# A change to a kernel

A Trainium2 kernel in Tile for eight cores. Each change is traced through the code before it is run; then its result is given, and at the end why.

## The inputs

From the reference program:

~~~python
D_MODEL = 2048
BATCH = 1
SEQ = 256
DEPTH = 1
HEAD_DIM = 128
N_HEADS = D_MODEL // HEAD_DIM
N_HEADS_SB = N_HEADS // 2
N_HEADS_DIL = N_HEADS - N_HEADS_SB
D_SB = N_HEADS_SB * HEAD_DIM
D_DIL = N_HEADS_DIL * HEAD_DIM
QKV_WIDTH = 3 * (D_SB + D_DIL)
DILATED_BRANCHES = ((128, 1), (512, 4), (2048, 16))
QUERY_BLOCK = 128
D_FF = 5504
CONV_WIDTH = 3
ROPE_THETA = 10000.0
RMS_EPS = 1e-6
kernel_name = 'hybrid_stickbreaking_dilated_convffn_layer'
_drawn_inputs = setup_float32
def setup_float32(seed: int = 0) -> dict:
    key = jax.random.key(0)
    ks = jax.random.split(key, 16)
    f32 = jnp.float32
    def gain(k, n):
        return 1.0 + 0.05 * jax.random.normal(k, (DEPTH, n), f32)
    return {
        'x': jax.random.normal(ks[0], (BATCH, SEQ, D_MODEL), f32),
        'pre_mix_gain': gain(ks[1], D_MODEL),
        'post_mix_gain': gain(ks[2], D_MODEL),
        'pre_ffn_gain': gain(ks[3], D_MODEL),
        'post_ffn_gain': gain(ks[4], D_MODEL),
        'w_in': jax.random.normal(ks[5], (DEPTH, D_MODEL, QKV_WIDTH), f32) * D_MODEL ** -0.5,
        'sb_out_gain': gain(ks[6], D_SB),
        'dil_out_gain': gain(ks[7], D_DIL),
        'w_out': jax.random.normal(ks[8], (DEPTH, D_SB + D_DIL, D_MODEL), f32) * (D_SB + D_DIL) ** -0.5,
        'w_up': jax.random.normal(ks[9], (DEPTH, D_MODEL, 2 * D_FF), f32) * D_MODEL ** -0.5,
        'conv_w': jax.random.normal(ks[10], (DEPTH, CONV_WIDTH, 2 * D_FF), f32) * CONV_WIDTH ** -0.5,
        'conv_b': 0.02 * jax.random.normal(ks[11], (DEPTH, 2 * D_FF), f32),
        'w_down': jax.random.normal(ks[12], (DEPTH, D_FF, D_MODEL), f32) * D_FF ** -0.5,
    }
def setup_float32(seed=0):
    import zlib
    import numpy as np
    out = dict(_drawn_inputs(seed))
    spreads = {}
    factors = {'conv_b': 3.435}
    for name, (base, spread) in spreads.items():
        noise = np.random.default_rng([zlib.crc32(name.encode()), seed]).standard_normal(out[name].shape)
        drawn = base * np.exp(spread * noise) if base else spread * noise
        out[name] = __import__('jax').numpy.asarray(drawn.astype(out[name].dtype))
    for name, factor in factors.items():
        out[name] = (out[name] * factor).astype(out[name].dtype)
    return out
def setup_inputs():
    return {k: jnp.asarray(v).astype(jnp.bfloat16) for k, v in setup_float32(0).items()}
~~~

## The kernel

This version passes the check below.

~~~python
import math
import numpy as np
import concourse.bass as bass
from concourse import mybir
BF = mybir.dt.bfloat16
F32 = mybir.dt.float32
I32 = mybir.dt.int32
ACT = mybir.ActivationFunctionType
ALU = mybir.AluOpType
AX = mybir.AxisListType
D = 2048
FF = 5504
FL = FF // 8
EPS = 1e-6
NEG = -1e30
CORES = ("core_a", "core_b", "hbm")
def input_shard_spec():
    return {
        "w_out": (None, None, CORES),
        "w_down": (None, None, CORES),
    }
def _bf16(a):
    import ml_dtypes
    return np.asarray(a, dtype=np.float32).astype(ml_dtypes.bfloat16)
def _constants():
    i = np.arange(128)
    kk, qq = i[:, None], i[None, :]
    def dil_count(d):
        ok = d >= 0
        return (ok & (d <= 128)).astype(int) + (ok & (d % 4 == 0)) + (ok & (d % 16 == 0))
    hi = np.zeros((2, 128, 2, 128), np.float32)
    lo = np.zeros((2, 128, 2, 128), np.float32)
    for b, d in enumerate([qq + 128 - kk, qq - kk]):
        hi[0, :, b] = np.where(d > 0, 0.0, NEG)
        c = dil_count(d)
        lg = np.where(c > 0, np.log(np.maximum(c, 1)), NEG).astype(np.float32)
        h = _bf16(lg).astype(np.float32)
        hi[1, :, b] = h
        lo[1, :, b] = np.where(c > 0, lg - h, 0.0)
    tri = np.where(kk >= qq, -1.0, 0.0)
    ones = np.ones((128, 1), np.float32)
    inv = 10000.0 ** (-np.arange(0, 128, 2, dtype=np.float32) / np.float32(128))
    ang = np.arange(256, dtype=np.float32)[None, :] * inv.astype(np.float32)[:, None]
    cos = np.concatenate([np.cos(ang), np.cos(ang)], 0)
    sin = np.concatenate([np.sin(ang), np.sin(ang)], 0)
    rot = np.zeros((128, 128), np.float32)
    for d in range(64):
        rot[d + 64, d] = -1.0
        rot[d, d + 64] = 1.0
    s = 128.0 ** -0.25
    per = []
    for t in range(2):
        sb, dl = float(t == 0), float(t == 1)
        per.append(np.concatenate([
            (cos if t else np.ones_like(cos)) * s, (sin if t else np.zeros_like(sin)) * s, rot, ones * sb, ones * dl,
            hi[t].reshape(128, 256), lo[t].reshape(128, 256), tri * sb,
        ], 1))
    per = np.stack([per[r // 4] for r in range(8)])
    return _bf16(per), _bf16(np.eye(128))
def kernel(tc, ins, outs):
    nc = tc.nc
    out = outs[0]
    per_np, eye_np = _constants()
    per_d = nc.inline_tensor(per_np, name="per_core_tables")
    eye_d = nc.inline_tensor(eye_np, name="eye_table")
    WP = per_np.shape[2]
    sp, dve, act, pe, pool = nc.sync, nc.vector, nc.scalar, nc.tensor, nc.gpsimd
    from contextlib import ExitStack
    with ExitStack() as st:
        sb = st.enter_context(tc.sbuf_pool(name="sb", bufs=1))
        ps = st.enter_context(tc.psum_pool(name="ps", bufs=1))
        def T(shape, dt, name, tag=None):
            return sb.tile(shape, dt, name=name, **({"tag": tag} if tag else {}))
        def PS(shape, dt, name, bank):
            return ps.tile(shape, dt, name=name, tag=f"bank{bank}")
        HV = range(2)
        og = [T([128, 2, 8, 128], BF, f"og{h}") for h in HV]
        mg = [T([128, 8, 256], BF, f"mg{h}") for h in HV]
        sg1 = [T([8, 128], F32, f"sga{h}") for h in HV]
        sg2 = [T([8, 256], F32, f"sgb{h}") for h in HV]
        yg = [[T([128, 8, 256], BF, f"yg{h}{p}") for p in range(3)] for h in HV]
        fg = [T([128, 8, 256], BF, f"fg{h}") for h in HV]
        tg = [T([128, 8, 2], F32, f"tg{h}") for h in HV]
        xg = [b[:].rearrange("p i r t -> p (i r t)").rearrange("p (r c) -> p r c", r=8) for b in og]
        shared_bufs = og + mg + sg1 + sg2 + yg[0] + yg[1] + fg + tg
        cc = st.enter_context(tc.collective(
            replica_groups=[list(range(8))], shared_outs=[b[:] for b in shared_bufs], sems=len(shared_bufs) + 6))
        sems = iter(cc.sems)
        def gather(dst, mine, rows=False):
            dst = dst[:]
            s = next(sems)
            inc = cc.remote_dma_broadcast_einops(dst, mine, remote_sem=s,
                                                 repeat="R p f -> S (R p) f" if rows else "R p f -> S p R f")
            trigger = cc.last_trigger
            cc.wait_inc(s, inc, acquire=[dst])
            return trigger
        eye = T([128, 128], BF, "eye")
        rowsA = T([40, 128], BF, "rowsA")
        act.dma_start(out=eye[:], in_=eye_d[:, :])
        act.dma_start(out=rowsA[0:16, :], in_=ins["pre_mix_gain"].rearrange("o (k p) -> (o k) p", p=128))
        act.dma_start(out=rowsA[16:32, :], in_=ins["pre_ffn_gain"].rearrange("o (k p) -> (o k) p", p=128))
        act.preload_act_table_set("natural_log_exp_and_others")
        x = ins["x"][0]
        xs = T([128, 2, 2048], BF, "xs", tag="xs")
        for c in range(4):
            sp.dma_start(out=xs[:, :, c * 512:(c + 1) * 512], in_=x.rearrange("(h p) c -> p h c", p=128)[:, :, c * 512:(c + 1) * 512])
        pid = sp.partition_id()
        c256 = pid * 256
        w_in = ins["w_in"][0].rearrange("(k p) c -> p k c", p=128)
        woff = (pid % 4) * 256 + (pid // 4) * 3072
        hoff = (pid % 4) * 256
        win = [T([128, 4, 3, 256], BF, f"win{k}", tag=f"w{k}") for k in range(4)]
        def load_win(kc, g):
            return sp.dma_start(out=win[kc][:, :, g, :], in_=w_in[:, kc * 4:kc * 4 + 4, bass.ds(woff + g * 1024, 256)])
        tab = T([128, WP], BF, "tab")
        per_r = per_d[bass.ds(pid, 1), :, :].rearrange("o p w -> (o p) w")
        for kc in range(4):
            for g in range(2):
                load_win(kc, g)
        sp.dma_start(out=tab[:, 0:642], in_=per_r[:, 0:642])
        load_win(0, 2)
        sp.dma_start(out=tab[:, 642:], in_=per_r[:, 642:])
        bulk = [load_win(kc, 2) for kc in range(1, 4)]
        for row, name, off in ((32, "post_mix_gain", c256), (34, "pre_ffn_gain", c256), (36, "sb_out_gain", hoff), (38, "dil_out_gain", hoff)):
            sp.dma_start(out=rowsA[row:row + 2, :], in_=ins[name][:, bass.ds(off, 256)].rearrange("o (k p) -> (o k) p", p=128))
        xo = T([128, 2, 256], BF, "xo")
        bulk.append(sp.dma_start(out=xo[:], in_=x.rearrange("(h p) c -> p h c", p=128)[:, :, bass.ds(c256, 256)]))
        def sync_after(i, j, why):
            tc.add_manual_dep(i.ins, j.ins.name, mybir.DependencyInfo(mybir.DependencyClass.Sync, mybir.DependencyReason.DATA), reason=why)
        def paced(depth=5, **kw):
            i = sp.dma_start(**kw)
            if len(bulk) >= depth:
                sync_after(i, bulk[-depth], "pace bulk loads")
            bulk.append(i)
            return i
        wo = T([128, 16, 256], BF, "wo", tag="xs")
        w_o = ins["w_out"][0].rearrange("(k p) c -> p k c", p=128)
        for i in range(4):
            paced(out=wo[:, i * 4:i * 4 + 4], in_=w_o[:, i * 4:i * 4 + 4])
        g3b = T([128, 256], BF, "g3b")
        sp.dma_start(out=g3b[:], in_=ins["post_ffn_gain"][:, bass.ds(c256, 256)].to_broadcast([128, 256]))
        rowsB = T([8, FL], BF, "rowsB")
        cw, cb = ins["conv_w"][0], ins["conv_b"]
        fo = pid * FL
        for g in range(2):
            o = fo + g * FF
            sp.dma_start(out=rowsB[g * 4:g * 4 + 3, :], in_=cw[:, bass.ds(o, FL)])
            sp.dma_start(out=rowsB[g * 4 + 3:g * 4 + 4, :], in_=cb[:, bass.ds(o, FL)])
        w_up = ins["w_up"][0].rearrange("(k p) c -> p k c", p=128)
        wuA = [T([128, 8, 752], BF, f"wuA{i}") for i in range(2)]
        wuB = [T([128, 8, 624], BF, f"wuB{i}") for i in range(2)]
        w_up_loads = []
        for grp in (((wuA, 0, 0, 0, 320), (wuB, 0, 1, 0, 256)), ((wuB, 256, 0, 320, 688),), ((wuA, 320, 1, 256, 688),)):
            for i in range(2):
                for dst, o, g, a, b in grp:
                    for k0 in range(0, 8, 2):
                        w_up_loads.append(paced(out=dst[i][:, k0:k0 + 2, o:o + b - a], in_=w_up[:, i * 8 + k0:i * 8 + k0 + 2, bass.ds(fo + g * FF + a, b - a)]))
        wdt = [T([128, 12, 256], BF, f"wd{i}", tag=f"w{i}") for i in range(4)]
        w_dn = ins["w_down"][0].rearrange("(r f) c -> f r c", r=8)
        tiles = [(0, 128), (128, 256), (320, 448), (448, 576), (576, 688), (256, 320)]
        for j in range(6):
            a, b = tiles[j]
            for r in range(0, 8, 4):
                i, e = divmod(j * 8 + r, 12)
                paced(depth=2, out=wdt[i][0:b - a, e:e + 4, :], in_=w_dn[a:b, r:r + 4])
        def wup(k, g, j):
            a, b = tiles[j]
            if j == 5:
                return wuA[k // 8][:, k % 8, 256:384]
            if g == 0:
                return wuA[k // 8][:, k % 8, a:b] if b <= 320 else wuB[k // 8][:, k % 8, a - 64:b - 64]
            return wuB[k // 8][:, k % 8, a:b] if b <= 256 else wuA[k // 8][:, k % 8, a + 64:b + 64]
        cosT, sinT, rotm, flags = tab[:, 0:256], tab[:, 256:512], tab[:, 512:640], tab[:, 640:642]
        m_hi, m_lo, tri = tab[:, 642:898], tab[:, 898:1154], tab[:, 1154:1282]
        E = mybir.EngineType
        st.enter_context(tc.manual_schedule(engines={E.PE, E.DVE, E.Activation, E.Pool}))
        warm = T([128, 512], BF, "warm")
        dve.memset(warm[:], 0.0)
        eyef = T([128, 128], F32, "eyef")
        ones256 = T([128, 256], BF, "ones256")
        pool.memset(ones256[:], 1.0)
        epsc = T([128, 1], F32, "epsc")
        pool.memset(epsc[:], EPS)
        onesm = T([128, 128], BF, "onesm")
        pool.memset(onesm[:], 1.0 / 128.0)
        ones8 = T([8, 128], F32, "ones8")
        pool.memset(ones8[:], 1.0)
        usA = [T([128, 2, 130], F32, f"usA{j}") for j in range(6)]
        for j in range(6):
            pool.memset(usA[j][:, :, 0:2], 0.0)
        ys = [[T([128, 2, 128], BF, f"ys{h}{p}") for p in range(3)] for h in HV]
        for h in HV:
            pool.memset(ys[h][2][:], 0.0)
        pool.tensor_copy(eyef[:], eye[:])
        def keep_warm(n, bank):
            w = PS([128, 512], F32, "wps", bank)
            for _ in range(n):
                pe.matmul(w[:], lhsT=warm[:, 0:128], rhs=warm[:], start=True, stop=True)
        keep_warm(7, 3)
        gA = T([128, 40], F32, "gA")
        hT = T([128, 16, 256], BF, "hT", tag="hT")
        x2T = T([128, 16, 256], BF, "x2T", tag="x2T")
        sxp = T([128, 2, 4], F32, "sxp")
        junk = T([128, 512], BF, "junk")
        qk = [PS([128, 4, 128], F32, f"qk{h}", h) for h in HV]
        ptx = []
        def x2_chunk(q):
            for kk in range(4):
                k = q * 4 + kk
                if q < 2:
                    act.activation(x2T[:, k, :], ptx[q][:, kk, :], ACT.Copy, scale=gA[:, 16 + k:17 + k])
                else:
                    dve.tensor_scalar(out=x2T[:, k, :], in0=ptx[q][:, kk, :], scalar1=gA[:, 16 + k:17 + k], scalar2=None, op0=ALU.mult)
        for q in range(4):
            ptx.append(PS([128, 4, 256], BF, f"ptx{q}", 4 + q))
            for h in HV:
                for kk in range(4):
                    k = q * 4 + kk
                    pe.transpose(ptx[q][:, kk, h * 128:(h + 1) * 128], xs[:, h, k * 128:(k + 1) * 128], eye[:])
            if q == 0:
                pt = PS([128, 32], BF, "ptA", 2)
                pe.transpose(pt[:], rowsA[0:32, :], eye[0:32, 0:32])
                dve.tensor_copy(gA[:, 0:32], pt[:])
            for h in HV:
                act.activation(junk[:], xs[:, h, q * 512:(q + 1) * 512], ACT.Square, accum_out=sxp[:, h, q:q + 1])
            for kk in range(4):
                k = q * 4 + kk
                dve.tensor_scalar(out=hT[:, k, :], in0=ptx[q][:, kk, :], scalar1=gA[:, k:k + 1], scalar2=None, op0=ALU.mult)
        x2_chunk(0)
        def qk_mm(h, ks, gs=(0, 1)):
            for k in ks:
                for n in range(4):
                    i, g = divmod(n, 2)
                    if g not in gs:
                        continue
                    pe.matmul(qk[h][:, n, :], lhsT=win[k // 4][:, k % 4, g, i * 128:(i + 1) * 128], rhs=hT[:, k, h * 128:(h + 1) * 128],
                              start=(k == 0 and n == 0), stop=(k == 15 and n == 3))
        def v_mm(h, ks):
            for k in ks:
                pe.matmul(vp[h][:], lhsT=hT[:, k, h * 128:(h + 1) * 128], rhs=win[k // 4][:, k % 4, 2, :],
                          start=(k == 0), stop=(k == 15))
        sx = T([128, 2], F32, "sx")
        dve.reduce_sum(out=sx[:], in_=sxp[:], axis=AX.X)
        def rsqrt_mean(dst, src, tmp):
            act.activation(tmp, src, ACT.Ln, scale=1.0 / D, bias=epsc[:])
            return act.activation(dst, tmp, ACT.Exp, scale=-0.5)
        sxb = T([128, 256], F32, "sxb")
        r0b = T([128, 256], BF, "r0b")
        cosr = T([128, 256], BF, "cosr")
        sinr = T([128, 256], BF, "sinr")
        f32t = T([128, 256], F32, "f32t")
        keep_warm(3, 3)
        qk_mm(0, range(0, 4))
        qk_mm(1, range(0, 2))
        qk_mm(0, range(4, 8))
        spx = PS([128, 256], F32, "spx", 3)
        for h in HV:
            pe.matmul(spx[:, h * 128:(h + 1) * 128], lhsT=sx[:, h:h + 1].to_broadcast([128, 128]), rhs=eyef[:], start=True, stop=True)
        rsqrt_mean(r0b[:], spx[:], f32t[:])
        r0 = T([128, 2], F32, "r0")
        r0t = T([128, 2], F32, "r0t")
        qk_mm(0, range(8, 12))
        x2_chunk(1)
        x2_chunk(2)
        for g in range(2):
            qk_mm(0, range(12, 16), (g,))
        def each(name, shape, dt, tag=None):
            return [T(shape, dt, f"{name}{h}", tag=tag and f"{tag}{h}") for h in HV]
        q0, t1, t2 = each("q0_", [128, 4, 128], BF, "gl"), each("t1_", [128, 4, 128], BF, "ta"), each("t2_", [128, 4, 128], BF, "tb")
        qr = [T([128, 4, 128], BF, f"qr{h}") for h in HV]
        za, spl, P = ([T([128, 2, 1 + h, 128], dt, f"{n}{h}", tag=f"{n}{h}") for h in HV] for n, dt in (("za", F32), ("spl", BF), ("P", BF)))
        mx, dg, sq = each("mx", [128, 2], F32), each("dgm", [128, 2, 128], BF), each("sq", [128, 2, 2, 128], BF)
        d2, oT, vs = each("d2_", [128, 2, 128], F32), each("oT", [128, 2, 128], BF), each("vs", [128, 256], BF)
        TS = [slice(h * 128, (h + 1) * 128) for h in HV]
        isf = T([128, 2], F32, "isf")
        nall, ndil, dones, sones = (T([128, 128], BF, n) for n in ("nall", "ndil", "dones", "sones"))
        def bc(ap, n, at=1):
            shape = list(ap.shape)
            shape.insert(at, n)
            return ap.unsqueeze(at).to_broadcast(shape)
        def rope_a(h):
            act.activation(q0[h][:], qk[h][:], ACT.Copy)
            dve.tensor_tensor(out=t1[h][:], in0=q0[h][:], in1=bc(cosr[:, TS[h]], 4), op=ALU.mult)
        def rope_b(h, bank):
            rp = PS([128, 4, 128], F32, f"rp{h}", bank)
            pe.matmul(rp[:], lhsT=rotm, rhs=q0[h][:], start=True, stop=True)
            dve.tensor_tensor(out=t2[h][:], in0=rp[:], in1=bc(sinr[:, TS[h]], 4), op=ALU.mult)
            dve.tensor_tensor(out=qr[h][:], in0=t1[h][:], in1=t2[h][:], op=ALU.add)
        def scores(name, h, last, bank):
            t = PS([128, 2, 1 + h, 128], F32, f"{name}{h}", bank)
            a = 0 if h else 128
            for n, m in enumerate((m_hi, m_lo)):
                pe.matmul(t[:].rearrange("p i b q -> p i (b q)"), lhsT=eye[:], rhs=bc(m[:, a:256], 2), start=(n == 0), stop=False)
            for i in HV:
                for b in range(1 + h):
                    pe.matmul(t[:, i, b, :], lhsT=qr[b][:, 2 * i + 1, :], rhs=qr[h][:, 2 * i, :], start=False, stop=(last and i == 1 and b == h))
            return t
        def sp_a(h, z):
            act.activation(za[h][:], z[:], ACT.Abs)
            act.activation(za[h][:], za[h][:], ACT.Exp, scale=-1.0)
            act.activation(za[h][:], za[h][:], ACT.Ln, bias=1.0)
        def sp_b(h, z):
            dve.scalar_tensor_tensor(out=spl[h][:], in0=z[:], scalar=0.0, in1=za[h][:], op0=ALU.max, op1=ALU.add)
        def row_max(h, bank):
            t = PS([128, 2, 128 * (1 + h)], F32, f"zq{h}", bank)
            for b in range(1 + h):
                m = m_hi[:, 0:128] if b < h else m_hi[:, 128:256]
                pe.matmul(t[:, :, b * 128:(b + 1) * 128], lhsT=m, rhs=bc(eye[:], 2), start=(b == 0), stop=False)
            for i in HV:
                for b in range(1 + h):
                    pe.matmul(t[:, i, b * 128:(b + 1) * 128], lhsT=qr[h][:, 2 * i, :], rhs=qr[b][:, 2 * i + 1, :], start=False, stop=(i == 1 and b == h))
            return t
        def max_dg(h, t):
            dve.reduce_max(out=mx[h][:], in_=t[:], axis=AX.X)
            for i in HV:
                dve.tensor_scalar(out=dg[h][:, i, :], in0=eye[:], scalar1=mx[h][:, i:i + 1], scalar2=None, op0=ALU.mult)
        def probs(h, z2):
            pe.matmul(z2[:], lhsT=ndil[:], rhs=bc(dg[h][:], 1 + h, 2), start=False, stop=False)
            if h:
                pe.matmul(z2[:, :, 0, :], lhsT=nall[:], rhs=spl[h][:, :, 1, :], start=False, stop=False)
            pe.matmul(z2[:], lhsT=tri, rhs=spl[h][:], start=False, stop=True)
            act.activation(P[h][:], z2[:], ACT.Exp)
        def heads_a(h, bank, bank2):
            den = PS([128, 2, 128], F32, f"den{h}", bank2)
            pe.matmul(den[:], lhsT=sones[:], rhs=ones256[:], start=True, stop=False)
            for b in range(1 + h):
                pe.matmul(den[:], lhsT=dones[:], rhs=P[h][:, :, b, :], start=False, stop=(b == h))
            act.activation(sq[h][:, 1], den[:], ACT.Square, scale=math.sqrt(EPS))
            n = PS([128, 2, 128], F32, f"nd{h}", bank)
            for i in HV:
                for b in range(1 + h):
                    pe.matmul(n[:, i, :], lhsT=vs[b][:, i * 128:(i + 1) * 128], rhs=P[h][:, i, b, :], start=(b == 0), stop=(b == h))
            act.activation(sq[h][:, 0], n[:], ACT.Square)
            return n
        def heads_b(h, n, bank):
            ss = PS([128, 2, 128], F32, f"ss{h}", bank)
            for a in (1, 0):
                pe.matmul(ss[:], lhsT=onesm[:], rhs=sq[h][:, a], start=(a == 1), stop=(a == 0))
            act.activation(d2[h][:], ss[:], ACT.Ln)
            act.activation(d2[h][:], d2[h][:], ACT.Exp, scale=-0.5)
        def heads_c(h, n):
            for i in HV:
                dve.scalar_tensor_tensor(out=oT[h][:, i, :], in0=n[:, i, :], scalar=hg[:, i:i + 1], in1=d2[h][:, i, :], op0=ALU.mult, op1=ALU.mult)
                gather(og[h][:, i], oT[h][:, i])
        x2_chunk(3)
        dve.tensor_tensor(out=cosr[:], in0=r0b[:], in1=cosT, op=ALU.mult)
        dve.tensor_tensor(out=sinr[:], in0=r0b[:], in1=sinT, op=ALU.mult)
        pool.tensor_copy(isf[:], flags)
        for t, src, col, m in ((nall, ones256, 0, -1.0), (ndil, ones256, 1, -1.0), (dones, ones256, 1, 1.0), (sones, onesm, 0, 1.0)):
            pool.tensor_scalar(out=t[:], in0=src[:, 0:128], scalar1=isf[:, col:col + 1], scalar2=m, op0=ALU.mult, op1=ALU.mult)
        rope_a(0)
        act.activation(sxb[:], spx[:], ACT.Copy)
        rsqrt_mean(r0[:], sx[:], r0t[:])
        qk_mm(1, range(2, 4))
        rope_b(0, 4)
        vp = [PS([128, 256], F32, "vp0", 2)]
        v_mm(0, range(0, 8))
        zA = scores("z", 0, True, 5)
        sp_a(0, zA)
        zqA = row_max(0, 6)
        max_dg(0, zqA)
        sp_b(0, zA)
        yA = scores("y", 0, False, 7)
        v_mm(0, range(8, 16))
        act.activation(vs[0][:], vp[0][:], ACT.Copy, scale=r0[:, 0:1])
        probs(0, yA)
        hg = T([128, 2], F32, "hg")
        gg = T([128, 2], F32, "gg")
        ptb = PS([128, 8], BF, "ptb", 3)
        pe.transpose(ptb[:], rowsA[32:40, :], eye[32:40, 32:40])
        dve.tensor_copy(gA[:, 32:40], ptb[:])
        dve.tensor_scalar(out=hg[:], in0=gA[:, 36:38], scalar1=isf[:, 0:1], scalar2=None, op0=ALU.mult)
        dve.scalar_tensor_tensor(out=hg[:], in0=gA[:, 38:40], scalar=isf[:, 1:2], in1=hg[:], op0=ALU.mult, op1=ALU.add)
        dve.tensor_tensor(out=gg[:], in0=gA[:, 32:34], in1=gA[:, 34:36], op=ALU.mult)
        qk_mm(1, range(4, 5))
        nA = heads_a(0, 0, 6)
        qk_mm(1, range(5, 7))
        heads_b(0, nA, 4)
        heads_c(0, nA)
        qk_mm(1, range(7, 16))
        rope_a(1)
        vp.append(PS([128, 256], F32, "vp1", 3))
        v_mm(1, range(0, 8))
        rope_b(1, 5)
        xoT = T([128, 2, 256], BF, "xoT")
        def own_x(bank):
            pxo = PS([128, 2, 256], BF, "pxo", bank)
            for c in range(2):
                for h in HV:
                    pe.transpose(pxo[:, c, TS[h]], xo[:, h, c * 128:(c + 1) * 128], eye[:])
            act.activation(xoT[:], pxo[:], ACT.Copy)
        ms, sqm, mraw, m1 = (each(n, [128, 2, 128], BF) for n in ("ms", "sqm", "mraw", "m1"))
        prod = each("prod", [128, 2, 2, 128], BF)
        st1, st2r = each("st1", [1, 128], F32), each("st2r", [1, 256], F32)
        def out_proj(h, banks):
            mp = [PS([128, 128], F32, f"mp{h}{c}", banks[c]) for c in range(2)]
            for i in range(2):
                for c in range(2):
                    for r in range(8):
                        pe.matmul(mp[c][:], lhsT=wo[:, 2 * r + i, c * 128:(c + 1) * 128], rhs=og[h][:, i, r, :],
                                  start=(i == 0 and r == 0), stop=(i == 1 and r == 7))
            for c in range(2):
                act.activation(sqm[h][:, c], mp[c][:], ACT.Square)
                dve.tensor_scalar(out=ms[h][:, c], in0=mp[c][:], scalar1=gg[:, c:c + 1], scalar2=None, op0=ALU.mult)
            return mp
        def mix_send(h, mp, bank):
            s1 = PS([1, 128], F32, f"s1_{h}", bank)
            for c in range(2):
                pe.matmul(s1[:], lhsT=ones256[:, 0:1], rhs=sqm[h][:, c], start=(c == 0), stop=(c == 1))
            act.activation(st1[h][:], s1[:], ACT.Copy)
            gather(sg1[h], st1[h][:], rows=True)
            for c in range(2):
                act.activation(mraw[h][:, c], mp[c][:], ACT.Copy)
            return gather(mg[h], ms[h][:].rearrange("p c t -> p (c t)"))
        def cross_a0(h):
            for c in range(2):
                dve.tensor_scalar(out=m1[h][:, c], in0=mraw[h][:, c], scalar1=gA[:, 32 + c:33 + c], scalar2=None, op0=ALU.mult)
        def cross_a(h):
            dve.tensor_tensor(out=prod[h][:, :, 0], in0=m1[h][:], in1=xoT[:, :, TS[h]], op=ALU.mult)
            dve.tensor_tensor(out=prod[h][:, :, 1], in0=m1[h][:], in1=m1[h][:], op=ALU.mult)
        def cross_b(h, bank):
            s2 = PS([1, 256], F32, f"s2_{h}", bank)
            for c in range(2):
                pe.matmul(s2[:], lhsT=ones256[:, 0:1], rhs=prod[h][:, c], start=(c == 0), stop=(c == 1))
            dve.tensor_copy(st2r[h][:], s2[:])
            gather(sg2[h], st2r[h][:], rows=True)
        r1w = each("r1w", [128, 128], BF)
        r1f, tq, r2s = (each(n, [128, 128], F32) for n in ("r1f", "tq", "r2s"))
        r1t, r2t = (each(n, [128, 128], F32, "rt") for n in ("r1t", "r2t"))
        x1T = T([128, 2, 16, 128], BF, "x1T", tag="hT")
        def mix_norm(h, bank):
            p = PS([128, 128], F32, f"sm{h}", bank)
            pe.matmul(p[:], lhsT=ones8[:], rhs=sg1[h][:], start=True, stop=True)
            rsqrt_mean(r1w[h][:], p[:], r1t[h][:])
            act.activation(r1f[h][:], r1t[h][:], ACT.Exp, scale=-0.5)
        def x1_chunk(h, q):
            a, b = ((0, 2), (2, 6), (6, 10), (10, 16))[q]
            dst = x1T[:, h, a:b, :]
            dve.tensor_tensor(out=dst, in0=mg[h][:, a // 2:b // 2].rearrange("p r (c t) -> p (r c) t", c=2), in1=bc(r1w[h][:], b - a), op=ALU.mult)
            dve.tensor_tensor(out=dst, in0=dst, in1=x2T[:, a:b, TS[h]], op=ALU.add)
        def x1_norm(h, bank):
            p = PS([128, 2, 128], F32, f"sn{h}", bank)
            pe.matmul(p[:], lhsT=ones8[:], rhs=sg2[h][:], start=True, stop=True)
            t = tq[h][:]
            dve.tensor_tensor(out=t, in0=r1f[h][:], in1=p[:, 1], op=ALU.mult)
            dve.scalar_tensor_tensor(out=t, in0=p[:, 0], scalar=2.0, in1=t, op0=ALU.mult, op1=ALU.add)
            dve.tensor_tensor(out=t, in0=t, in1=r1f[h][:], op=ALU.mult)
            dve.tensor_tensor(out=t, in0=t, in1=sxb[:, TS[h]], op=ALU.add)
            return rsqrt_mean(r2s[h][:], t, r2t[h][:])
        x1o = T([128, 2, 256], BF, "x1o")
        def residual_a(h):
            pool.tensor_tensor(out=m1[h][:], in0=m1[h][:], in1=bc(r1w[h][:], 2), op=ALU.mult)
        def residual_b(bank):
            mn = PS([128, 2, 256], F32, "mn", bank)
            pe.matmul(mn[:], lhsT=eye[:], rhs=xo[:], start=True, stop=False)
            for h in HV:
                for c in range(2):
                    pe.matmul(mn[:, h, TS[c]], lhsT=m1[h][:, c], rhs=eye[:], start=False, stop=(h == 1 and c == 1))
            act.activation(x1o[:], mn[:], ACT.Copy)
            for h in HV:
                gather(xg[h], x1o[:, h])
        gB = T([128, 48], F32, "gB")
        def conv_params(bank):
            ptc = PS([128, 7, 8], BF, "ptc", bank)
            for j, (a, b) in enumerate(tiles[:5] + [(256, 384), (192, 320)]):
                pe.transpose(ptc[0:b - a, j, :], rowsB[:, a:b], eye[0:8, 0:8])
            return ptc
        def conv_params_copy(ptc):
            dve.tensor_copy(gB[:, 0:32], ptc[:, 0:4, :].rearrange("p j s -> p (j s)"))
            dve.tensor_copy(gB[0:112, 32:40], ptc[0:112, 4, :])
            dve.tensor_copy(gB[0:64, 40:44], ptc[0:64, 5, 0:4])
            dve.tensor_copy(gB[64:128, 40:44], ptc[64:128, 6, 4:8])
        class Tile:
            def __init__(self, j, h, bank, acc):
                self.j, self.h, self.bank, self.tag = j, h, bank, acc
                self.n = tiles[j][1] - tiles[j][0] if j < 5 else 128
                self.G = 1 if j == 5 else 2
                self.u = None
            def mm(self, ks=range(16), gs=(0, 1)):
                if self.u is None:
                    self.u = PS([128, 2, 128], F32, f"u{self.j}{self.h}", self.bank)
                    self.first = True
                for k in ks:
                    for g in gs[:self.G]:
                        pe.matmul(self.u[0:self.n, g, :], lhsT=wup(k, g, self.j), rhs=x1T[:, self.h, k, :],
                                  start=self.first, stop=(k == 15 and g == self.G - 1))
                        self.first = False
            def conv_a(self):
                n, G, j, h = self.n, self.G, self.j, self.h
                self.us = us = usA[j] if h == 0 else T([128, 2, 130], F32, f"usB{j}", tag=("za1", "spl1")[j % 2])
                if h:
                    pool.tensor_copy(us[0:n, 0:G, 0:2], usA[j][0:n, 0:G, 128:130])
                dve.tensor_tensor(out=us[0:n, 0:G, 2:130], in0=self.u[0:n, 0:G, :], in1=bc(r2s[h][0:n, :], G), op=ALU.mult)
                self.acc = T([128, 2, 128], F32, f"acc{j}{h}", tag=self.tag)
                for g in range(G):
                    col = j * 8 + g * 4
                    act.activation(self.acc[0:n, g], us[0:n, g, 2:130], ACT.Identity, scale=gB[0:n, col + 2:col + 3], bias=gB[0:n, col + 3:col + 4])
            def tap(self, g, tap):
                n, col = self.n, self.j * 8 + g * 4 + tap
                dve.scalar_tensor_tensor(out=self.acc[0:n, g], in0=self.us[0:n, g, tap:tap + 128], scalar=gB[0:n, col:col + 1], in1=self.acc[0:n, g], op0=ALU.mult, op1=ALU.add)
            def conv_b(self, split=False):
                n = self.n
                split = split and self.G == 2
                if split:
                    t = T([128, 128], F32, f"tap{self.j}{self.h}", tag=("za0", "P1")[self.j % 2])
                    col = self.j * 8 + 4
                    act.activation(t[0:n], self.us[0:n, 1, 0:128], ACT.Copy, scale=gB[0:n, col:col + 1])
                for g in range(self.G):
                    self.tap(g, 1)
                    if g == 0 or not split:
                        self.tap(g, 0)
                if split:
                    pool.tensor_tensor(out=self.acc[0:n, 1], in0=self.acc[0:n, 1], in1=t[0:n], op=ALU.add)
            def gelu(self):
                self.gl = T([128, 128], F32, f"gel{self.j}{self.h}", tag=f"gl{self.j % 2}")
                if self.j < 5:
                    return act.activation(self.gl[0:self.n], self.acc[0:self.n, 0], ACT.Gelu_apprx_tanh)
                return act.activation(self.gl[64:128], self.acc[0:64, 0], ACT.Gelu_apprx_tanh)
            def send(self):
                j, n, y = self.j, self.n, ys[self.h][self.j // 2]
                if j < 5:
                    pool.tensor_tensor(out=y[0:n, j % 2], in0=self.gl[0:n], in1=self.acc[0:n, 1], op=ALU.mult)
                else:
                    pool.tensor_tensor(out=y[0:64, 1], in0=self.gl[64:128], in1=self.acc[64:128, 0], op=ALU.mult)
                if j % 2:
                    gather(yg[self.h][j // 2], y[:].rearrange("p a t -> p (a t)"))
        def down(h, f, cols, j):
            n = tiles[j][1] - tiles[j][0]
            for r in range(8):
                pe.matmul(f, lhsT=yg[h][j // 2][0:n, r, TS[j % 2]], rhs=wdt[(j * 8 + r) // 12][0:n, (j * 8 + r) % 12, cols],
                          start=(j == 0 and r == 0), stop=(j == 5 and r == 7))
        mp = out_proj(0, (0, 2))
        mgA = mix_send(0, mp, 6)
        sync_after(w_up_loads[11], mgA, "keep the queue short for the mix exchange")
        v_mm(1, range(8, 16))
        zB = scores("z", 1, True, 7)
        act.activation(vs[1][:], vp[1][:], ACT.Copy, scale=r0[:, 1:2])
        cross_a0(0)
        mix_norm(0, 3)
        sp_a(1, zB)
        zqB = row_max(1, 4)
        own_x(5)
        yB = scores("y", 1, False, 6)
        x1_chunk(0, 0)
        max_dg(1, zqB)
        keep_warm(2, 0)
        x1_chunk(0, 1)
        sp_b(1, zB)
        TAGS = ("ta0", "tb0", "ta1", "tb1")
        A = [Tile(j, 0, (0, 2, 4, 5, 6, 0)[j], TAGS[(0, 1, 2, 3, 0, 1)[j]]) for j in range(6)]
        B = [Tile(j, 1, (1, 3, 2, 4, 5, 6)[j], TAGS[(2, 3, 0, 1, 2, 3)[j]]) for j in range(6)]
        for q, ks in enumerate((range(0, 2), range(2, 6), range(6, 10), range(10, 16))):
            A[0].mm(ks)
            A[1].mm(ks)
            if q == 0:
                x1_chunk(0, 2)
            if q == 1:
                probs(1, yB)
                x1_chunk(0, 3)
                cross_a(0)
                cross_b(0, 5)
            if q == 2:
                nB = heads_a(1, 1, 7)
        heads_b(1, nB, 3)
        heads_c(1, nB)
        A[2].mm(range(0, 8), gs=(0,))
        x1_norm(0, 7)
        A[2].mm(range(8, 16), gs=(0,))
        ptc = conv_params(5)
        conv_params_copy(ptc)
        A[0].conv_a()
        A[1].conv_a()
        A[3].mm(gs=(0,))
        A[0].conv_b()
        A[1].conv_b()
        mp = out_proj(1, (1, 3))
        A[4].mm(range(8), gs=(0,))
        mix_send(1, mp, 7)
        cross_a0(1)
        cross_a(1)
        A[4].mm(range(8, 16), gs=(0,))
        cross_b(1, 7)
        A[2].mm(gs=(1,))
        mix_norm(1, 7)
        A[2].conv_a()
        A[3].mm(range(8), gs=(1,))
        x1_chunk(1, 0)
        x1_chunk(1, 1)
        A[3].mm(range(8, 16), gs=(1,))
        last = x1_norm(1, 7)
        with tc.issue_after(last.ins):
            act.preload_act_table_set("gelu_apprx_tanh_and_others")
        x1_chunk(1, 2)
        x1_chunk(1, 3)
        for t in A[0:2]:
            t.gelu()
            t.send()
        for h in HV:
            residual_a(h)
        A[3].conv_a()
        A[2].conv_b()
        seq = A[2:] + B
        for n, t in enumerate(seq):
            if n + 1 < len(seq) and n:
                nx = seq[n + 1]
                nx.mm(gs=(1,) if nx is A[4] else (0, 1))
                nx.conv_a()
            if t is not A[2]:
                t.conv_b(True)
            last = t.gelu()
            if n:
                seq[n - 1].send()
            if n == 4:
                residual_b(7)
        with tc.issue_after(last.ins):
            act.preload_act_table_set("natural_log_exp_and_others")
        seq[-1].send()
        st2 = [T([128, 2], F32, f"st2{h}") for h in HV]
        for h in HV:
            dve.memset(st2[h][:], 0.0)
        fs = [T([128, 256], BF, f"fs{h}") for h in HV]
        s2 = T([128, 2], F32, "s2")
        r3 = T([128, 2], F32, "r3")
        r3t = T([128, 2], F32, "r3t")
        fin = T([128, 2, 2048], BF, "fin", tag="hT")
        sc = T([128, 2, 512], BF, "sc", tag="x2T")
        pieces = [[slice(0, 256)], TS]
        for h in HV:
            for a, cols in enumerate(pieces[h]):
                w = cols.stop - cols.start
                f = PS([128, w], F32, f"fp{h}{a}", 1 + h + a)
                for j in range(6):
                    down(h, f[:], cols, j)
                act.activation(junk[:, 0:w], f[:], ACT.Square, accum_out=st2[h][:, a:a + 1])
                if a == len(pieces[h]) - 1:
                    gather(tg[h], st2[h][:])
                dve.tensor_tensor(out=fs[h][:, cols], in0=f[:], in1=g3b[:, cols], op=ALU.mult)
                gather(fg[h][:, :, cols], fs[h][:, cols])
            dve.reduce_sum(out=s2[:, h:h + 1], in_=tg[h][:].rearrange("p r s -> p (r s)"), axis=AX.X)
            rsqrt_mean(r3[:, h:h + 1], s2[:, h:h + 1], r3t[:, h:h + 1])
            def cut(c):
                return [t.rearrange("p r c -> p (r c)")[:, c * 512:(c + 1) * 512] for t in (
                    fin[:, h].rearrange("p (r c) -> p r c", c=256), xg[h], fg[h][:])]
            def store(c):
                sp.dma_start(out=out[0, h * 128:(h + 1) * 128, c * 512:(c + 1) * 512], in_=fin[:, h, c * 512:(c + 1) * 512])
            for n, c in enumerate((1, 3)):
                o, x1, f = cut(c)
                act.activation(sc[:, n], f, ACT.Copy, scale=r3[:, h:h + 1])
                o0, x10, f0 = cut(c - 1)
                dve.scalar_tensor_tensor(out=o0, in0=f0, scalar=r3[:, h:h + 1], in1=x10, op0=ALU.mult, op1=ALU.add)
                store(c - 1)
                dve.tensor_tensor(out=o, in0=sc[:, n], in1=x1, op=ALU.add)
                store(c)
~~~

## The check

Each version is built for the chip and then run in the instruction-level simulator with its race detector on. The run must end, and the outputs must be finite and agree with the reference within bounds. A version can fail by a data race, a semaphore race, a deadlock, NaN or inf, wrong values, a read of memory that it has not written, or a refusal by the build. The simulator fills memory that was never written with NaN and refuses most reads of bytes that still belong to an earlier tile. Tile gives a tile its slot at its first write; tiles of one tag take their slots in the order in which the code first writes them, while other ready work may be reordered; a deadlock over slots is found when the kernel is built.

## Change 1, to the kernel above

~~~diff
--- before.py
+++ after.py
@@ -204,10 +204,10 @@
         junk = T([128, 512], BF, "junk")
         qk = [PS([128, 4, 128], F32, f"qk{h}", h) for h in HV]
         ptx = []
-        def x2_chunk(q):
-            for kk in range(4):
+        def x2_chunk(q, kks=range(4)):
+            for kk in kks:
                 k = q * 4 + kk
-                if q < 2:
+                if q in (0, 3):
                     act.activation(x2T[:, k, :], ptx[q][:, kk, :], ACT.Copy, scale=gA[:, 16 + k:17 + k])
                 else:
                     dve.tensor_scalar(out=x2T[:, k, :], in0=ptx[q][:, kk, :], scalar1=gA[:, 16 + k:17 + k], scalar2=None, op0=ALU.mult)
@@ -342,7 +342,6 @@
             for i in HV:
                 dve.scalar_tensor_tensor(out=oT[h][:, i, :], in0=n[:, i, :], scalar=hg[:, i:i + 1], in1=d2[h][:, i, :], op0=ALU.mult, op1=ALU.mult)
                 gather(og[h][:, i], oT[h][:, i])
-        x2_chunk(3)
         dve.tensor_tensor(out=cosr[:], in0=r0b[:], in1=cosT, op=ALU.mult)
         dve.tensor_tensor(out=sinr[:], in0=r0b[:], in1=sinT, op=ALU.mult)
         pool.tensor_copy(isf[:], flags)
@@ -351,6 +350,7 @@
         rope_a(0)
         act.activation(sxb[:], spx[:], ACT.Copy)
         rsqrt_mean(r0[:], sx[:], r0t[:])
+        x2_chunk(3, range(2))
         qk_mm(1, range(2, 4))
         rope_b(0, 4)
         vp = [PS([128, 256], F32, "vp0", 2)]
@@ -364,6 +364,7 @@
         v_mm(0, range(8, 16))
         act.activation(vs[0][:], vp[0][:], ACT.Copy, scale=r0[:, 0:1])
         probs(0, yA)
+        x2_chunk(3, range(2, 4))
         hg = T([128, 2], F32, "hg")
         gg = T([128, 2], F32, "gg")
         ptb = PS([128, 8], BF, "ptb", 3)
@@ -380,7 +381,7 @@
         qk_mm(1, range(7, 16))
         rope_a(1)
         vp.append(PS([128, 256], F32, "vp1", 3))
-        v_mm(1, range(0, 8))
+        v_mm(1, range(0, 2))
         rope_b(1, 5)
         xoT = T([128, 2, 256], BF, "xoT")
         def own_x(bank):
@@ -400,7 +401,9 @@
                         pe.matmul(mp[c][:], lhsT=wo[:, 2 * r + i, c * 128:(c + 1) * 128], rhs=og[h][:, i, r, :],
                                   start=(i == 0 and r == 0), stop=(i == 1 and r == 7))
             for c in range(2):
-                act.activation(sqm[h][:, c], mp[c][:], ACT.Square)
+                last = act.activation(sqm[h][:, c], mp[c][:], ACT.Square)
+                if h == 0 and c == 1:
+                    sync_after(w_up_loads[11], last, "keep the queue short for the mix exchange")
                 dve.tensor_scalar(out=ms[h][:, c], in0=mp[c][:], scalar1=gg[:, c:c + 1], scalar2=None, op0=ALU.mult)
             return mp
         def mix_send(h, mp, bank):
@@ -530,12 +533,13 @@
                 pe.matmul(f, lhsT=yg[h][j // 2][0:n, r, TS[j % 2]], rhs=wdt[(j * 8 + r) // 12][0:n, (j * 8 + r) % 12, cols],
                           start=(j == 0 and r == 0), stop=(j == 5 and r == 7))
         mp = out_proj(0, (0, 2))
-        mgA = mix_send(0, mp, 6)
-        sync_after(w_up_loads[11], mgA, "keep the queue short for the mix exchange")
-        v_mm(1, range(8, 16))
+        mix_send(0, mp, 6)
+        v_mm(1, range(2, 16))
+        ptc = conv_params(5)
         zB = scores("z", 1, True, 7)
         act.activation(vs[1][:], vp[1][:], ACT.Copy, scale=r0[:, 1:2])
         cross_a0(0)
+        conv_params_copy(ptc)
         mix_norm(0, 3)
         sp_a(1, zB)
         zqB = row_max(1, 4)
@@ -549,7 +553,7 @@
         TAGS = ("ta0", "tb0", "ta1", "tb1")
         A = [Tile(j, 0, (0, 2, 4, 5, 6, 0)[j], TAGS[(0, 1, 2, 3, 0, 1)[j]]) for j in range(6)]
         B = [Tile(j, 1, (1, 3, 2, 4, 5, 6)[j], TAGS[(2, 3, 0, 1, 2, 3)[j]]) for j in range(6)]
-        for q, ks in enumerate((range(0, 2), range(2, 6), range(6, 10), range(10, 16))):
+        for q, ks in enumerate((range(0, 2), range(2, 6), range(6, 10), range(10, 13), range(13, 16))):
             A[0].mm(ks)
             A[1].mm(ks)
             if q == 0:
@@ -558,32 +562,30 @@
                 probs(1, yB)
                 x1_chunk(0, 3)
                 cross_a(0)
-                cross_b(0, 5)
             if q == 2:
                 nB = heads_a(1, 1, 7)
-        heads_b(1, nB, 3)
-        heads_c(1, nB)
-        A[2].mm(range(0, 8), gs=(0,))
+                cross_b(0, 5)
+            if q == 3:
+                heads_b(1, nB, 3)
+                heads_c(1, nB)
+        A[2].mm(gs=(0,))
         x1_norm(0, 7)
-        A[2].mm(range(8, 16), gs=(0,))
-        ptc = conv_params(5)
-        conv_params_copy(ptc)
         A[0].conv_a()
         A[1].conv_a()
         A[3].mm(gs=(0,))
         A[0].conv_b()
         A[1].conv_b()
+        A[4].mm(gs=(0,))
         mp = out_proj(1, (1, 3))
-        A[4].mm(range(8), gs=(0,))
+        A[2].mm(range(8), gs=(1,))
         mix_send(1, mp, 7)
         cross_a0(1)
         cross_a(1)
-        A[4].mm(range(8, 16), gs=(0,))
+        A[2].mm(range(8, 16), gs=(1,))
         cross_b(1, 7)
-        A[2].mm(gs=(1,))
+        A[3].mm(range(8), gs=(1,))
         mix_norm(1, 7)
         A[2].conv_a()
-        A[3].mm(range(8), gs=(1,))
         x1_chunk(1, 0)
         x1_chunk(1, 1)
         A[3].mm(range(8, 16), gs=(1,))
@@ -638,16 +640,20 @@
                 gather(fg[h][:, :, cols], fs[h][:, cols])
             dve.reduce_sum(out=s2[:, h:h + 1], in_=tg[h][:].rearrange("p r s -> p (r s)"), axis=AX.X)
             rsqrt_mean(r3[:, h:h + 1], s2[:, h:h + 1], r3t[:, h:h + 1])
-            def cut(c):
-                return [t.rearrange("p r c -> p (r c)")[:, c * 512:(c + 1) * 512] for t in (
+            def piece(a, b):
+                return [t.rearrange("p r c -> p (r c)")[:, a:b] for t in (
                     fin[:, h].rearrange("p (r c) -> p r c", c=256), xg[h], fg[h][:])]
-            def store(c):
-                sp.dma_start(out=out[0, h * 128:(h + 1) * 128, c * 512:(c + 1) * 512], in_=fin[:, h, c * 512:(c + 1) * 512])
-            for n, c in enumerate((1, 3)):
-                o, x1, f = cut(c)
+            def fused(a, b):
+                o, x1, f = piece(a, b)
+                dve.scalar_tensor_tensor(out=o, in0=f, scalar=r3[:, h:h + 1], in1=x1, op0=ALU.mult, op1=ALU.add)
+                sp.dma_start(out=out[0, h * 128:(h + 1) * 128, a:b], in_=o)
+            def split(n, a, b):
+                o, x1, f = piece(a, b)
                 act.activation(sc[:, n], f, ACT.Copy, scale=r3[:, h:h + 1])
-                o0, x10, f0 = cut(c - 1)
-                dve.scalar_tensor_tensor(out=o0, in0=f0, scalar=r3[:, h:h + 1], in1=x10, op0=ALU.mult, op1=ALU.add)
-                store(c - 1)
                 dve.tensor_tensor(out=o, in0=sc[:, n], in1=x1, op=ALU.add)
-                store(c)
+                sp.dma_start(out=out[0, h * 128:(h + 1) * 128, a:b], in_=o)
+            fused(0, 256)
+            fused(256, 512)
+            split(0, 512, 1024)
+            fused(1024, 1536)
+            split(1, 1536, 2048)
~~~

### Trace

1. Hunks in order.
- `x2_chunk` gains `kks`. Chunks 0 and 3 now go to ScalarE, chunks 1 and 2 to VectorE. Touches `ptx[q]` (banks 4 to 7), `x2T`, `gA`.
- The full `x2_chunk(3)` before `cosr` is removed. `x2_chunk(3, range(2))` follows the `r0` `rsqrt_mean`; `x2_chunk(3, range(2, 4))` follows `probs(0, yA)`.
- `v_mm(1, ...)` is split at 2 instead of 8 (`vp1`, bank 3).
- `sync_after(w_up_loads[11], ...)` hangs on the second `Square` of `out_proj(0)` instead of `mgA`.
- `conv_params(5)` and its copy move before `zB` and before `mix_norm(0, 3)` (bank 5, `gB`).
- The first A loop has five pieces; `cross_b(0, 5)`, `heads_b(1, nB, 3)` and `heads_c` move (banks 5, 3, 1).
- The `A[2]`, `A[3]`, `A[4]` matmuls are redistributed around `out_proj(1)` and `mix_send(1)` (banks 4, 5, 6).
- The final output stage is recut into 256-, 256- and 512-column pieces.

2. `x2_chunk`, engines. `act.activation(x2T[:, k, :], ptx[q][:, kk, :], ACT.Copy, scale=gA[:, 16 + k:17 + k])` for q = 3 reads PSUM bf16 and writes SBUF; the Trainium skill's PSUM page lets ScalarE read any dtype there. `gA` columns 28 to 31 were written at q = 0 by `dve.tensor_copy(gA[:, 0:32], pt[:])`. For q = 1 and 2, VectorE reads one PSUM tensor and a pointer scalar. Coverage: kk 0,1 then 2,3, so k = 12,13 then 14,15; `x2T` is complete before `x1_chunk(0, 3)` reads 10 to 15. Operands and coverage are fine; what remains is how long `ptx[3]` lives.

3. Lifetime of `ptx[3]`. `ptx.append(PS([128, 4, 256], BF, f"ptx{q}", 4 + q))` gives q = 3 the tag `bank7`. The pool is `ps` with `bufs=1`, so each bank tag has one slot. Who takes `bank7` next? In the printed order after the transposes: `zA = scores("z", 0, True, 5)` takes bank 5, `zqA = row_max(0, 6)` bank 6, and `yA = scores("y", 0, False, 7)` bank 7. The call of `scores` both creates `y0` and issues its first write, the mask matmul `pe.matmul(t[:]..., lhsT=eye[:], ..., start=(n == 0))`.

Under the old order all four copies of chunk 3 stood before `rope_a(0)`, so every reader of `ptx3` preceded that matmul. Under the new order the readers are k = 12, 13 before `qk_mm(1, range(2, 4))`, and k = 14, 15 after `probs(0, yA)`. Two readers of the old tile of `bank7` therefore come after the new tile of that tag has been written and read in the program.

4. Can those two late readers run before `yA` needs the slot? They are ScalarE instructions. The line `tc.manual_schedule(engines={E.PE, E.DVE, E.Activation, E.Pool})` places ScalarE under the written order, and the Trainium skill describes the ScalarE queue as strict FIFO. On ScalarE the written order from there is: `sp_a` (Abs, Exp, Ln on `zA`), the `vs[0]` copy, then inside `probs(0, yA)` `act.activation(P[h][:], z2[:], ACT.Exp)`, then the two `x2T` copies for k = 14 and 15. So the `Exp` that reads `y0` is ahead of the copies that read `ptx3`.

Following the cycle:
- The first `y0` matmul on TensorE needs the slot of `bank7`, which is freed only after every access to `ptx3`, the copies of k = 14 and 15 included.
- Those copies are behind the `Exp` of `probs(0, yA)` on ScalarE.
- That `Exp` reads `z2`, which is `y0`, so it needs the `y0` matmuls.
Each waits on the next, and one slot leaves no alternative. TensorE also stands still for everything later, such as `v_mm(0, range(8, 16))`, whose result the `vs[0]` copy ahead of the `Exp` needs too.

5. Could another reading avoid the cycle: the slot passing to `y0` while `ptx3` still has readers? Then the late copies would read bytes that belong to a later tile. The release depends on all accessors of a tile, so the wait rather than the early handover is what the printed rules give. The other chunks: `x2_chunk(2)` (bank 6) precedes `row_max(0, 6)`, and `x2_chunk(1)` (bank 5) precedes `scores("z", 0, True, 5)`; only chunk 3 is caught.

6. `v_mm(1)`: k = 0, 1 then 2 to 15; `start=(k == 0)`, `stop=(k == 15)` on bank 3, and nothing takes bank 3 before the `vs[1]` copy, as `mix_norm(0, 3)` follows it. Sound.

7. `sync_after(w_up_loads[11], last, ...)`. The `Square` needs `og[0]` and `wo`; the `wo` loads stand before the `w_up` loads on SP, and so do the tables. The new source is earlier than `mgA`, and no load after index 11 feeds it. No new cycle from this edge.

8. `conv_params(5)`: `rowsB` is loaded before `w_up`. Bank 5 previously held `rp1`, read by `rope_b(1, 5)`, which precedes. `conv_params_copy(ptc)` precedes `own_x(5)`, so `ptc` is done before `pxo` takes the bank. `gB` is first read in `conv_a`, later.

9. A loop: pieces 0-1, 2-5, 6-9, 10-12, 13-15 cover 16 values of k. At q = 2 `heads_a(1, 1, 7)` takes bank 1 after `qk1` was read by `rope_a(1)`, and bank 7 after `zB` was read by `sp_b`. `cross_b(0, 5)` takes bank 5 after `own_x`'s copy. `heads_b` takes bank 3 after `sm0` was read. `A[3]` later takes bank 5 after `s2_0` was copied. No inversion here.

10. `A[2]` uses bank 4 with g = 0 complete, then g = 1 in halves; `self.first` is true only once, so the second group finds clear bits in its own columns and overwrites first. `A[2].conv_a` follows g = 1's last k. `A[4]` g = 0 completes before `out_proj(1, (1, 3))`; its g = 1 stays in the `seq` loop. Bank 7 passes sn0, s1_1, s2_1, sm1, sn1 in order, each read first.

11. Tail: pieces 0-256, 256-512, 512-1024, 1024-1536, 1536-2048 cover 2048 columns; `sc[:, 0]` and `sc[:, 1]` hold 512 each. Shapes agree, and each store follows its write.

12. Weighing. One fault was found: `ptx3` and `y0` share the single slot of `bank7`, and the moved half of `x2_chunk(3)` reads `ptx3` behind the instruction that reads `y0` on the same in-order engine. It holds on every schedule, since both engines keep written order. The expected failure is a deadlock over a slot, found while the kernel is built. The stale-tile read of step 5 is the lesser alternative.

Verdict before the run: it deadlocks (chance of passing: 3 in 100).

### Result

The version deadlocked.

~~~text
concourse.bass_interp.DeadlockException: Deadlock detected!
Tile y0_519 (needed by I-520, InstMatmult from kernel.py::293) is waiting for a slot of tag 'bank7' of pool 'ps' (bufs=1); all of that tag's slots are held by ptx3_320.
If the tiles on a line above must be live at the same time, raise bufs= for their tag or give some of them another tag.
Core 0, ins I-186, InstDMACopy from kernel.py::131 deadlocked waiting for instruction I-688, InstActivation from kernel.py::404 to complete in instruction I-186
Core 0, ins I-187, InstDMACopy from kernel.py::131 deadlocked waiting for instruction I-186, InstDMACopy from kernel.py::131 to start in instruction I-187
Core 0, ins I-188, InstDMACopy from kernel.py::131 deadlocked waiting for instruction I-187, InstDMACopy from kernel.py::131 to start in instruction I-188
Core 0, ins I-193, InstDMACopy from kernel.py::131 deadlocked waiting for instruction I-188, InstDMACopy from concourse/kernel
~~~

## Trying a fix

Steps 3 and 4 found it: I-520 is the `y0` matmul waiting for `bank7`, held by `ptx3`, whose last readers are queued behind the `Exp` of `probs(0, yA)`. The paced load I-186 waits for I-688, the `Square` of the new `sync_after`, which the stall never reaches.

~~~diff
--- before.py
+++ after.py
@@ -361,9 +361,9 @@
         max_dg(0, zqA)
         sp_b(0, zA)
+        x2_chunk(3, range(2, 4))
         yA = scores("y", 0, False, 7)
         v_mm(0, range(8, 16))
         act.activation(vs[0][:], vp[0][:], ACT.Copy, scale=r0[:, 0:1])
         probs(0, yA)
-        x2_chunk(3, range(2, 4))
         hg = T([128, 2], F32, "hg")
         gg = T([128, 2], F32, "gg")
~~~

The copies of k = 14 and 15 now follow `sp_a(0, zA)` and precede both the `y0` matmuls and their `Exp`. They need only `ptx3` and `gA`, so `bank7` can be freed. Chunk 3 stays split and on ScalarE. The moved `conv_params`, `cross_b`, `heads_b` and A matmuls each take a bank after its last written reader. The remaining risk is a later fault that this deadlock hid, chiefly in the reordered exchanges; it looks small. Chance of passing: 90 in 100.

The patched version passed the check.

The pass confirms that placing the last readers of `ptx3` ahead of everything on ScalarE that needs `y0` ends the cycle, and no fault hidden behind it showed; the patched version was not run on a chip. The patch cures the fault. It gives up keeping the last two copies behind the `Exp`: the `y0` matmuls now wait for them. They could also stand before `sp_a(0, zA)`. No run tested the other hunks alone.

## Why change 1 failed

The deciding rule is Tile's: a tag with `bufs=1` has one slot, and a new tile gets it only when every access to the old tile is done. The code supplies the written order of ScalarE. Before the change, the whole `x2_chunk(3)` stood before `rope_a(0)`, ahead of `yA`. The build stops while the instructions are being ordered, so no program exists and nothing reaches a chip.

The trace in hindsight. The forecast was right, by the right cause. Steps 3 and 4 decided it, and both hold: step 3 put the two tiles on one slot, and step 4 followed the late copies behind the `Exp`. The result settles the doubt of step 5: the slot was held, not handed over early, so the stale read did not occur. The patched version keeps the hunks that steps 6 to 11 cleared, and it passed with them.

To carry over. When a read of a PSUM tile is moved later under a manual schedule, list the next tile of its bank tag with `bufs=1` and check that no reader of the old tile stands, on an in-order engine, behind an instruction that needs the new one, directly or through waits on other engines.
